# A change to a kernel

A Trainium2 kernel in raw Bass. Each change is traced through the code before it is run; then its result is given, and at the end why.

## The inputs

From the reference program:

~~~python
D_MODEL = 2048
BATCH = 1
SEQ = 512
DEPTH = 1
DEC_BATCH = 8
DEC_SEQ = 8
PAST_LEN = 2048
PAGE_SIZE = 128
MIX_WIDTH = D_MODEL
ATTN_WIDTH = MIX_WIDTH // 2
CONV_DIM = MIX_WIDTH - ATTN_WIDTH
HEAD_DIM = 64
N_HEADS = ATTN_WIDTH // HEAD_DIM
KV_HEADS = 4
Q_PER_KV = N_HEADS // KV_HEADS
KV_WIDTH = KV_HEADS * HEAD_DIM
N_BRANCH = 3
BLOCK = 64
N_SEL = 16
WINDOW = 512
CONV_W = 3
D_FF = 4 * D_MODEL
ALPHA = (2.0 * DEPTH) ** 0.25
BETA = (8.0 * DEPTH) ** -0.25
LN_EPS = 1e-5
Q_BLOCK = 32
NEG = -1e30
FORCED_SCORE = 1e9
PROJ_SPLITS = (ATTN_WIDTH, 2 * KV_WIDTH, 2 * KV_WIDTH, 2 * KV_WIDTH, N_HEADS * N_BRANCH, CONV_DIM, CONV_DIM, CONV_DIM)
PROJ_WIDTH = sum(PROJ_SPLITS)
kernel_name = 'nsa_shortconv_hymba_deepnorm_step'
_drawn_inputs = setup_inputs
def setup_inputs(seed: int = 0) -> dict:
    key = jax.random.key(seed)
    ks = jax.random.split(key, 20)
    nrm = jax.random.normal
    f32 = jnp.float32
    n_pages = PAST_LEN // PAGE_SIZE
    n_pool = (DEC_BATCH * n_pages * 5) // 4
    win_buf = min(WINDOW, PAST_LEN)
    page_table = jax.random.permutation(ks[6], n_pool)[:DEC_BATCH * n_pages].reshape(DEC_BATCH, n_pages).astype(jnp.int32)
    return {
        'x_prompt': nrm(ks[0], (BATCH, SEQ, D_MODEL), f32),
        'x_sample': nrm(ks[1], (DEC_BATCH, DEC_SEQ, D_MODEL), f32),
        'cache_cmp': nrm(ks[2], (DEPTH, n_pool, PAGE_SIZE, 2, KV_HEADS, HEAD_DIM), f32),
        'cache_slc': nrm(ks[3], (DEPTH, n_pool, PAGE_SIZE, 2, KV_HEADS, HEAD_DIM), f32),
        'cache_win': nrm(ks[4], (DEPTH, DEC_BATCH, win_buf, 2, KV_HEADS, HEAD_DIM), f32),
        'state_conv': nrm(ks[5], (DEPTH, DEC_BATCH, CONV_W - 1, CONV_DIM), f32),
        'page_table': page_table,
        'w_in': nrm(ks[7], (DEPTH, D_MODEL, PROJ_WIDTH), f32) * D_MODEL ** -0.5,
        'w_cmp_k': (1.0 + 0.1 * nrm(ks[8], (DEPTH, BLOCK, HEAD_DIM), f32)) / BLOCK,
        'w_cmp_v': (1.0 + 0.1 * nrm(ks[9], (DEPTH, BLOCK, HEAD_DIM), f32)) / BLOCK,
        'conv_w': nrm(ks[10], (DEPTH, CONV_W, CONV_DIM), f32) * CONV_W ** -0.5,
        'w_out': nrm(ks[11], (DEPTH, MIX_WIDTH, D_MODEL), f32) * (MIX_WIDTH ** -0.5 * BETA),
        'ln1_g': 1.0 + 0.02 * nrm(ks[12], (DEPTH, D_MODEL), f32),
        'ln1_b': 0.02 * nrm(ks[13], (DEPTH, D_MODEL), f32),
        'w_mlp1': nrm(ks[14], (DEPTH, D_MODEL, D_FF), f32) * D_MODEL ** -0.5,
        'w_mlp2': nrm(ks[15], (DEPTH, D_FF, D_MODEL), f32) * (D_FF ** -0.5 * BETA),
        'ln2_g': 1.0 + 0.02 * nrm(ks[16], (DEPTH, D_MODEL), f32),
        'ln2_b': 0.02 * nrm(ks[17], (DEPTH, D_MODEL), f32),
    }
def setup_inputs(seed=0):
    import zlib
    import numpy as np
    out = dict(_drawn_inputs(seed))
    spreads = {}
    factors = {'cache_cmp': 6.808,
     'cache_slc': 5.639,
     'w_cmp_k': 8.0,
     'w_cmp_v': 8.0,
     'ln1_g': 2.784,
     'ln1_b': 2.677,
     'ln2_g': 2.906,
     'ln2_b': 2.826}
    for name, (base, spread) in spreads.items():
        noise = np.random.default_rng([zlib.crc32(name.encode()), seed]).standard_normal(out[name].shape)
        drawn = base * np.exp(spread * noise) if base else spread * noise
        out[name] = jnp.asarray(drawn.astype(out[name].dtype))
    for name, factor in factors.items():
        out[name] = (out[name] * factor).astype(out[name].dtype)
    return out
~~~

## The kernel

This version passes the check below. Parts that the changes do not touch are left out, as marked.

~~~python
from contextlib import ExitStack
import numpy as np
import concourse.bass as bass
from concourse import mybir
ALU = mybir.AluOpType
ACT = mybir.ActivationFunctionType
AX = mybir.AxisListType
F32 = mybir.dt.float32
F32R = mybir.dt.float32r
I32 = mybir.dt.int32
U32 = mybir.dt.uint32
P = 128
D = 2048
TP = 512
NB, TS = 8, 8
TN = NB * TS
T = TP + TN
TH = T // 2
PAGE, NPAGE = 128, 16
PAST = PAGE * NPAGE
WIN = 512
HD = 64
G, R = 4, 4
BLK = 64
NBLK = PAST // BLK
PBLK = TP // BLK
NSEL = 16
FORCED = 3
CONV = 1024
FF = 8192
EPS = 1e-5
NEG = -1e30
SCALE = HD ** -0.5
ALPHA = 2.0 ** 0.25
KT = D // P
PT_TOK = TP // P
C_Q, C_KV, C_G, C_XIN = 0, 1024, 2560, 2608
C_BG, C_CG = C_XIN + CONV, C_XIN + 2 * CONV
NG = 3 * G * R
NKV = 12
KV_CMP, KV_SLC, KV_WIN = 0, 4, 8
NCONV = CONV // P
S_GATE = 0
S_CONV = 1
S_Q = S_CONV + 3 * NCONV
S_KV = S_Q + 8
S_OUT = S_KV + NKV
S_MLP = S_OUT + KT
CHUNK = 1024
NCHUNK = FF // CHUNK
CT = CHUNK // P
END = S_MLP + NCHUNK * 2 * CT
P_GROUPS = ((), (), (0,), (1, 2), (3, 4), (5,))
P_GROUPS_LAST = ((), (), (0,), (1,), (), (2, 3, 4, 5))
RAW_OUT_DMAS = 5
UNIT_TILE = (0, 0, 3, 3, 1, 1, 2, 2)
UNIT_HEAD = (0, 1, 0, 1, 0, 1, 0, 1)
GROW = 8
GSEQ = P * GROW
NGATH = NB * PAST // GSEQ
XU = 4 * (PT_TOK + 1)
UNITS = PT_TOK * G * R
ROWW = 2 * G * HD
class Chain:
    def __init__(self, eng, sem):
        self.eng, self.sem, self.n, self.loop = eng, sem, 0, 0
    def __call__(self, ins):
        ins.then_inc(self.sem, 1)
        self.n += 1
        return self
    def wait(self):
        self.eng.wait_ge(self.sem, self.loop + self.n)
    def turns(self, count, per_turn):
        start, outer = self.n, self.loop
        with self.eng.Fori(0, count) as i:
            self.loop = outer + i * per_turn
            yield i
            assert self.n == start + per_turn, (self.n - start, per_turn)
        self.n, self.loop = start + per_turn * count, outer
DMAS = [2] * S_OUT + [RAW_OUT_DMAS] * KT + [2] * (END - S_MLP)
def raw_in(s, pairs=0):
    fixed = 16 * sum(DMAS[x] for x in range(s + 1) if x % 2 == s % 2)
    return fixed + pairs * (16 * DMAS[s])
def build(nc, x_prompt, x_sample, cache_cmp, cache_slc, cache_win, state_conv, page_table, w_in, w_cmp_k,
# ... lines 85 to 88 left out
    with ctx:
        def sem(name):
            return ctx.enter_context(nc.semaphore(name))
        base = -(-nc.sbuf_base // 64) * 64
        W0 = base
        A0 = W0 + 6 * 8192
# ... lines 95 to 98 left out
        def at(name, offset, shape, dt=F32):
            return nc.alloc_sbuf_tensor_at(name, shape, dt, offset=offset)
        def const(name, shape, dt=F32):
            t = at(name, fixed[0], shape, dt)
            fixed[0] += -(-int(np.prod(shape[1:])) * 4 // 32) * 32
            assert fixed[0] <= nc.sbuf_usable_end, (name, fixed[0], nc.sbuf_usable_end)
            return t
        w_raw = [at(f"w_raw{i}", W0 + 8192 * i, [P, 2048]) for i in range(2)]
        w_hi = [at(f"w_hi{i}", W0 + 8192 * (2 + i), [P, 2048], F32R) for i in range(2)]
        w_lo = [at(f"w_lo{i}", W0 + 8192 * (4 + i), [P, 2048], F32R) for i in range(2)]
# ... lines 109 to 119 left out
        ZW = 2 + TP + NB * (2 + TS)
# ... lines 121 to 134 left out
        before = at("before", W0 + 47232, [P, TS])
# ... lines 136 to 150 left out
        vbd = at("vbd", X0 + 14080, [P, 2 * R, P])
        sc = at("sc", X0 + 18176, [P, PT_TOK, P])
        cbias = at("cbias", C0 + 6912, [P, PT_TOK, PBLK])
        st1 = at("st1", X0 + 20352, [P, PT_TOK * 16])
        st2 = at("st2", X0 + 20608, [P, PT_TOK * 16])
        pct = at("pct", X0 + 20864, [P, TP])
        ss = at("ss", X0 + 22912, [P, NB, NBLK])
        pg = at("pg", X0 + 23936, [P, NB, NBLK])
        vals = at("vals", X0 + 24960, [P, NB, 40])
        st3 = at("st3", X0 + 26304, [P, NB])
        st4 = at("st4", X0 + 26336, [P, NB])
        m8 = at("m8", X0 + 38656, [P, NB, 8])
        m5 = at("m5", X0 + 38912, [P, NB, 8])
        pcts = at("pcts", X0 + 26368, [NBLK, NB, P])
        vcs = at("vcs", X0 + 30464, [NBLK, NB, 2, P])
        pS = [at(f"pS{i}", X0 + 4096 * i, [P, 2, TP]) for i in range(4)]
        pT = [at(f"pT{i}", X0 + (16384, 20480, 65536)[i], [P, 8, P]) for i in range(3)]
        assert X0 + 65536 + 4096 <= B0
        pq = [at(f"pq{i}", X0 + 24576 + 2048 * i, [P, TP]) for i in range(2)]
        pst = [at(f"pst{i}", X0 + 28672 + 64 * i, [P, 3, 2]) for i in range(4)]
        NS_COLS = PAST + TS + WIN + TS
        sg = [at(f"sg{i}", X0 + 16384 * ((i + 2) % 4), [P, GROW, ROWW]) for i in range(4)]
        assert X0 + 65536 <= B0
        wb = [at(f"wb{i}", W0 + 8192 * (1 - i), [P, WIN // P, ROWW]) for i in range(2)]
        sS = [at("sS0", W0 + 16384, [P, NS_COLS]), at("sS1", B0, [P, NS_COLS])]
        vn = [at(f"vn{i}", B0 + 10304 + 2048 * i, [TS, 2, G * HD]) for i in range(2)]
        kT = [at(f"kT{i}", B0 + 14400 + 4096 * i, [P, 2, 512]) for i in range(2)]
        NPB = 22
        sT = at("sT", B0 + 22592, [P, NPB, P])
        sq_ = [at(f"qb{i}", B0 + 33856 + 1024 * i, [P, 2, P]) for i in range(2)]
        sst = [at(f"sst{i}", B0 + 35904 + 64 * i, [P, 3, 2]) for i in range(2)]
        o_sb = [at(f"o_sb{i}", B0 + 36224 + 512 * i, [P, P]) for i in range(2)]
        smx = [at(f"smx{i}", B0 + 36032 + 64 * i, [P, 8]) for i in range(2)]
        mix_hi = at("mix_hi", A0, [P, KT, T], F32R)
        mix_lo = at("mix_lo", A0 + KT * T * 4, [P, KT, T], F32R)
        h_hi = at("h_hi", A0, [P, KT, T], F32R)
        h_lo = at("h_lo", A0 + KT * T * 4, [P, KT, T], F32R)
        x_r = at("x_r", B0, [P, KT, T])
        h_t = at("h_t", C0, [P, KT, T])
        f_hi = at("f_hi", B0, [P, CT, T], F32R)
        f_lo = at("f_lo", B0 + CT * T * 4, [P, CT, T], F32R)
        Y0 = B0 + KT * T * 4
        sqr = [at(f"sqr{i}", Y0 + 2304 * i, [P, T]) for i in range(2)]
        rstd = at("rstd", Y0 + 4608, [P, T])
        rl = [at(f"rl{i}", Y0 + 2304 * i, [P, T]) for i in range(2)]
        fs = [at(f"fs{i}", Y0 + 4608 + 2304 * i, [P, T]) for i in range(2)]
        o_rows = [at(f"o_rows{i}", A0 + 8192 * i, [P, D]) for i in range(PT_TOK + 1)]
        ident = const("ident", [P, P])
        means = const("means", [P, P])
        sel8 = const("sel8", [P, P // GROW])
        pars = const("pars", [88, P])
        pars_t = const("pars_t", [P, 88])
        st_t = const("st_t", [P, NCONV, NB, 2])
        zlast = const("zlast", [P, NCONV, 2 + 2 * NB])
        pt_i = const("pt_i", [NPAGE // 2, 2 * NB], I32)
        pt_f = const("pt_f", [NPAGE // 2, 2 * NB])
        w_of = const("w_of", [NPAGE // 2, 1])
        spread = const("spread", [NPAGE // 2, P])
        p_of = const("p_of", [P, 1])
        idx = const("idx", [P, NGATH], U32)
        idx1 = [const(f"idx1{i}", [P, 1], U32) for i in range(4)]
        h_sum = const("h_sum", [P, T])
        w_rows = at("w_rows", A0 + 4096, [BLK, 4 * HD])
        wt = const("wt", [P, 2, BLK])
        LN1G, LN1B, LN2G, LN2B, CW = 0, KT, 2 * KT, 3 * KT, 4 * KT
        ps = ctx.enter_context(nc.psum_tensor("ps", [P, 8, 512], F32))
        def banks(a, n, cols):
            return ps[:, a:a + n, 0:cols]
        def flat(a, cols, rows=P):
            return ps[0:rows, a:a + 2, :].rearrange("p b c -> p (b c)")[:, 0:cols]
        x_dram = nc.dram_tensor("x_scratch", [P, KT * T], F32).ap()
# ... lines 222 to 230 left out
        s_hi, s_lo, s_gemm, s_acc = sem("s_hi"), sem("s_lo"), sem("s_gemm"), sem("s_acc")
# ... lines 232 to 248 left out
        s_mhi, s_mlo, s_xr = sem("s_mhi"), sem("s_mlo"), sem("s_xr")
# ... lines 250 to 257 left out
        def times_cmp(v, m):
            rows = gath[v][:, :, m * G * HD:(m + 1) * G * HD].rearrange("p j (g d) -> p j g d", g=G)
            return nc.vector.tensor_tensor(rows, rows, wcmp[:, m, :, :].unsqueeze(2).broadcast_to([P, GROW, G, HD]), ALU.mult)
        def fold_rows(v, half, out):
            g = gath[v]
            return nc.vector.tensor_tensor(out, g[:, 0:half, :], g[:, half:2 * half, :], ALU.add)
        @block.sync
        def _(sp):
            for row, ap in ((LN1G, ln1_g), (LN1B, ln1_b), (LN2G, ln2_g), (LN2B, ln2_b)):
                sp.dma_start(pars[row:row + KT, :], ap.rearrange("o (k p) -> (o k) p", p=P)).then_inc(s_par, 16)
            sp.dma_start(pars[CW:CW + 3 * NCONV, :], conv_w.rearrange("o j (c p) -> (o j c) p", p=P)).then_inc(s_par, 16)
            sp.dma_start(st_in[:, :], state_conv.rearrange("o b j n -> (o b j) n")).then_inc(s_par, 16)
            sp.dma_start(pt_i[:, :], page_table.rearrange("b (h w) -> w (b h)", w=NPAGE // 2),
                         allow_slow_non_contiguous=True).then_inc(s_par, 16)
            for m in range(4):
                sp.dma_start(w_rows[:, m * HD:(m + 1) * HD], (w_cmp_k, w_cmp_v)[m // 2][0]).then_inc(s_wr, 16)
            def load(s, halves, it=0):
                if s >= 2 or not isinstance(it, int):
                    sp.wait_ge(s_lo, s - 1 + it)
                for dst, src in halves:
                    sp.dma_start(dst, src).then_inc(s_w[s % 2], 16)
            def by_k(s, src):
                _, kt, n = src.shape
                dst = w_raw[s % 2][:, :].rearrange("p (k n) -> p k n", n=n)
                return [(dst[:, h:h + kt // 2, :], src[:, h:h + kt // 2, :]) for h in (0, kt // 2)]
            def q_halves(s, a, r):
                dst = w_raw[s % 2][:, :].rearrange("p (k gl n) -> p k gl n", gl=2, n=HD)
                return [(dst[:, :, gl, :], w_q_v[:, :, a, gl, r, :]) for gl in range(2)]
            def conv_cols(u, c):
                return w_in_v[:, :, bass.ds((C_XIN, C_CG, C_BG)[u] + c * P, P)]
            load(S_GATE, by_k(0, w_in_v[:, :, C_G:C_G + P]))
            for t in range(PT_TOK):
                sp.dma_start(x_rows[:, t, :], x_prompt[0, t * P:(t + 1) * P, :]).then_inc(s_x[t], 16)
            sp.dma_start(x_rows[0:TN, PT_TOK, :], x_sample.rearrange("b t d -> (b t) d")).then_inc(s_x[PT_TOK], 16)
            load(S_CONV, by_k(1, conv_cols(0, 0)))
            sp.wait_ge(s_tr, XU)
# ... lines 294 to 321 left out
            for m, out in ((KV_CMP, new_cmp_sample), (KV_SLC, new_slc_sample)):
                sp.dma_start(out[0].rearrange("b t c g d -> (b t) (c g d)"), kvn[0:TN, PT_TOK, m * P:m * P + ROWW]).then_inc(s_kvout, 16)
            sp.dma_start(new_win_sample[0].rearrange("b t c g d -> b t (c g d)")[:, WIN - TS:WIN, :],
                         kvn[0:TN, PT_TOK, KV_WIN * P:KV_WIN * P + ROWW]).then_inc(s_kvout, 16)
            keep_rows = WIN - TS
            sp.dma_start(new_win_sample[0].rearrange("b (x y) c g d -> x b (y c g d)", y=4)[0:keep_rows // 4],
# ... lines 328 to 334 left out
            def load_window(h, i):
                sp.wait_ge(t_pv, 6 * h + 6 + 12 * i)
                sp.dma_start(wb[h][:, :, :].rearrange("p j c -> p (j c)"),
                             win_rows[:, bass.ds(2 * i + h, 1), :].rearrange("p b x -> p (b x)")).then_inc(s_wb[h], 16)
                for m, rows in ((0, new_slc[:, :, 1, :]), (1, new_win[WIN - TS:WIN, :, 1, :])):
                    sp.dma_start(vn[h][:, m, :], rows[:, bass.ds(2 * i + h, 1), :].rearrange("t b x -> t (b x)")).then_inc(s_vn[h], 16)
# ... lines 341 to 345 left out
            def out_loads(s, i, u):
                n = bass.ds(i * (2 * P) + u * P, P)
                dst = w_raw[s % 2]
                loads = [(dst[gl * HD:(gl + 1) * HD, 0:CONV].rearrange("p (r a n) -> p r a n", r=R, a=2)[:, :, a, :],
                          w_att_v[a, gl][:, :, n]) for a in range(2) for gl in range(2)]
                return loads + [(dst[:, CONV:2 * CONV].rearrange("p (k n) -> p k n", n=P), w_cnv_v[:, :, n])]
# ... lines 352 to 354 left out
            load(S_OUT + 1, out_loads(S_OUT + 1, 0, 1))
            sp.dma_start(x_r[:, :, :].rearrange("p k t -> p (k t)"), x_dram).then_inc(s_xr, 16)
            with sp.Fori(1, KT // 2) as i:
                for u in range(2):
# ... lines 359 to 370 left out
            for n in range(XU):
# ... lines 372 to 374 left out
                if t < PT_TOK:
                    sp.dma_start(y_prompt[0, t * P:(t + 1) * P, cols], o_rows[t][:, cols]).then_inc(s_out, 16)
                else:
                    sp.dma_start(y_sample.rearrange("b t d -> (b t) d")[:, cols], o_rows[t][0:TN, cols]).then_inc(s_out, 16)
            sp.wait_ge(s_out, 16 * (1 + XU))
            sp.wait_ge(s_zout, 32)
        @block.gpsimd
        def _(pool):
# ... lines 383 to 408 left out
            def cmp_gather(i, v):
                slot = v % 2
                pool.wait_ge(s_gfree, 1 + v + 2 * i)
                nc.gpsimd.tensor_copy(idx1[slot][:, :], idx[:, bass.ds(2 * i + v, 1)]).then_inc(s_idx1, 1)
                pool.wait_ge(s_idx1, 1 + v + 2 * i)
                pool.sem_inc(s_asked, 1)
                nc.gpsimd.indirect_dma_start(
                    gath[slot][:, :, :].rearrange("p j c -> p (j c)"), None, cmp_rows,
                    bass.IndirectOffsetOnAxis(ap=idx1[slot][:, 0:1], axis=0)).then_inc(s_gath[slot], 16)
            with pool.Fori(0, NGATH // 2) as i:
                for v in range(2):
                    cmp_gather(i, v)
            pool.wait_ge(s_acc, 2 + S_Q)
            pc(nc.gpsimd.memset(tri[:, :, :], 1.0))
            pc(nc.gpsimd.memset(gexp[:, :, :], 0.0))
# ... lines 424 to 439 left out
            pool.sem_inc(s_mask, 1)
            pool.wait_ge(s_gemm, 2 + S_OUT)
            pool.wait_ge(s_cmpv, 2 + NB)
            pc(nc.gpsimd.tensor_copy(cmp_t[:, :, :, :].rearrange("p b m n -> p (b m n)"),
# ... lines 444 to 451 left out
            def seq_q(h, i):
                pool.wait_ge(t_qk, 6 * h + 6 + 12 * i)
                nc.gpsimd.tensor_copy(sq_[h][:, :, :], qbd[:, bass.ds(2 * i + h, 1), :, :].rearrange("p b a n -> p (b a) n")).then_inc(t_qb, 1)
            def seq_gather(h, i):
                for hh in range(2):
                    pool.wait_ge(t_pv, 6 * h + 2 * hh + 2 + 12 * i)
                    nc.gpsimd.tensor_copy(idx1[2 * h + hh][:, :], idx[:, bass.ds(4 * i + 2 * h + hh, 1)]).then_inc(t_i, 1)
                    pool.wait_ge(t_i, 2 * h + hh + 1 + 4 * i)
                    pool.sem_inc(s_asked, 1)
                    nc.gpsimd.indirect_dma_start(
                        sg[2 * h + hh][:, :, :].rearrange("p j c -> p (j c)"), None, slc_rows,
                        bass.IndirectOffsetOnAxis(ap=idx1[2 * h + hh][:, 0:1], axis=0)).then_inc(s_sg[2 * h + hh], 16)
# ... lines 464 to 474 left out
        def split_hi(act, s, pairs=0):
            act.wait_ge(s_w[s % 2], raw_in(s, pairs))
            act.wait_ge(s_gemm, s + 1 + 2 * pairs)
            nc.scalar.activation(w_hi[s % 2][:, :], w_raw[s % 2][:, :], ACT.Copy).then_inc(s_hi, 1)
        def split_lo(dve, s, pairs=0):
            dve.wait_ge(s_hi, s + 1 + 2 * pairs)
            nc.vector.tensor_tensor(w_lo[s % 2][:, :], w_raw[s % 2][:, :], w_hi[s % 2][:, :].bitcast(F32),
                                    ALU.subtract).then_inc(s_lo, 1)
        def acc(s):
            return banks(2 * (s % 2), 2, TH)
        def y_copy(eng, n):
            q, t = n // (PT_TOK + 1), n % (PT_TOK + 1)
            rows = P if t < PT_TOK else TN
            eng.wait_ge(o_tr, n + 1)
            dst, src = o_rows[t][0:rows, q * 512:(q + 1) * 512], ps[0:rows, n % 8, :]
            if n % 2:
                nc.scalar.activation(dst, src, ACT.Copy).then_inc(o_cp[1], 1)
            else:
                nc.vector.tensor_copy(dst, src).then_inc(o_cp[0], 1)
        @block.scalar
        def _(act):
            split_hi(act, S_GATE)
            def x_parts_act(t, n, q):
                act.wait_ge(s_tr, 4 * t + q + 1)
                src = ps[:, q, :].rearrange("p (k c) -> p k c", c=P)[:, :, 0:n]
                cols = bass.ds(t * P, n)
                if q < 3:
                    nc.scalar.activation(x_t[:, 4 * q:4 * q + 4, cols], src, ACT.Copy).then_inc(s_xt, 1)
                nc.scalar.activation(x_hi[:, 4 * q:4 * q + 4, cols], src, ACT.Copy).then_inc(s_xhi, 1)
            with act.Fori(0, PT_TOK) as t:
                for q in range(4):
# ... lines 506 to 530 left out
            for j in range(2 * R):
                act.wait_ge(s_one, 11 + j)
                nc.scalar.activation(mix[:, j, 0:TP], ps[:, j % 4, :], ACT.Copy).then_inc(s_a, 1)
            def p_exp(u, r):
                act.wait_ge(s_mx, u + 3 + 16 * r)
                st, n = pst[u % 4], (UNIT_TILE[u % 8] + 1) * P
                for br in range(2):
                    last = nc.scalar.activation(pS[u % 4][:, br, 0:n], pS[u % 4][:, br, 0:n], ACT.Exp,
                                                bias=st[:, 0, br:br + 1], scale=-1.0, accum_out=st[:, 1, br:br + 1])
                last.then_inc(s_ex, 1)
            def p_q(a, r):
                nc.scalar.activation(pq[a][:, :], q_t[:, bass.ds(r, 1), a, 0:TP].rearrange("p r t -> p (r t)"), ACT.Copy, scale=SCALE).then_inc(s_q, 1)
            def p_act(r, last):
                for u in range(16):
                    nk = UNIT_TILE[u % 8] + 1
                    act.wait_ge(s_pt_, u + 5 + 16 * r)
                    act.wait_ge(s_pv, max(u, 2) + 16 * r)
                    nc.scalar.activation(pT[u % 3][:, 0:2 * nk, :].rearrange("p x q -> p (x q)"), flat(4, 2 * nk * P), ACT.Copy).then_inc(s_pe, 1)
                    if u + 2 < 16 or not last:
                        p_exp(u + 2, r)
                    if u in (7, 13) and not last:
                        act.wait_ge(s_qk, 1 + (8 if u == 7 else 16) + 16 * r)
                        p_q(u // 13, r + 1)
# ... lines 554 to 562 left out
            def k_copy(h, i, c):
                act.wait_ge(t_kt, 5 * h + c + 1 + 10 * i)
                act.wait_ge(t_qk, 6 * h + (10, 11, 13, 14, 15)[c] + 12 * i)
                kp = (h + c) % 2
                nc.scalar.activation(kT[kp][:, :, :], banks(2 * kp, 2, 512), ACT.Copy).then_inc(t_ke, 1)
            def s_exp(h, i):
                act.wait_ge(t_mx, h + 1 + 2 * i)
                for br, (c0, c1) in enumerate(((0, PAST + TS), (PAST + TS, NS_COLS))):
                    last = nc.scalar.activation(sS[h][:, c0:c1], sS[h][:, c0:c1], ACT.Exp,
                                                bias=sst[h][:, 0, br:br + 1], accum_out=sst[h][:, 1, br:br + 1])
                    last.then_inc(t_ex, 1)
            def p_copy(h, i, g):
                act.wait_ge(t_pt, 12 + 6 * h + g + 1 + 12 * i)
                act.wait_ge(t_pv, 6 * h + g + 7 + 12 * i)
                bank = 5 + 2 * (g % 2)
                if g < 5:
                    nc.scalar.activation(sT[:, 4 * g:4 * g + 4, :].rearrange("p x q -> p (x q)"), ps[:, bank, :], ACT.Copy).then_inc(t_pe, 1)
                else:
                    nc.scalar.activation(sT[0:TS, 20:22, :].rearrange("p x q -> p (x q)"), ps[0:TS, bank, 0:2 * P], ACT.Copy).then_inc(t_pe, 1)
            def o_copy(h, i):
                act.wait_ge(t_pv, 12 + 6 * h + 6 + 12 * i)
                nc.scalar.activation(o_sb[h][:, :], ps[:, 6, 0:P], ACT.Copy).then_inc(t_oc, 1)
# ... lines 585 to 635 left out
            def hidden_act(s, v, c, i):
                act.wait_ge(s_gemm, s + 3 + 16 * c + 2 * i)
                act.wait_ge(f_f, v + 1 + 8 * c + 2 * i)
                nc.scalar.activation(rl[v][:, :].rearrange("p (h t) -> p h t", h=2), acc(s), ACT.Relu).then_inc(f_rl, 1)
                act.wait_ge(f_f, 2 + v + 1 + 8 * c + 2 * i)
                nc.scalar.activation(f_hi[:, bass.ds(2 * i + v, 1), :], fs[v][:, :], ACT.Copy).then_inc(f_h, 1)
            def chunk_act(c, last):
                with act.Fori(0, CT // 2) as i:
                    for u in range(2):
                        hidden_act(S_MLP + u, u, c, i)
                        split_hi(act, S_MLP + u + 2, 8 * c + i)
                with act.Fori(0, CT // 2 - last) as i:
                    for u in range(2):
                        split_hi(act, S_MLP + CT + u + 2, 8 * c + i)
# ... lines 650 to 656 left out
        def _(dve):
# ... lines 658 to 673 left out
            def x_lo_part(t, n, q):
                src = ps[:, q, :].rearrange("p (k c) -> p k c", c=P)[:, :, 0:n]
                cols = bass.ds(t * P, n)
                dve.wait_ge(s_xhi, 4 * t + q + 1)
                if q == 3:
                    nc.vector.tensor_copy(x_t[:, 4 * q:4 * q + 4, cols], src).then_inc(s_xtd, 1)
                nc.vector.tensor_tensor(x_lo[:, 4 * q:4 * q + 4, cols], src,
                                        x_hi[:, 4 * q:4 * q + 4, cols].bitcast(F32), ALU.subtract).then_inc(s_xlo, 1)
            with dve.Fori(0, PT_TOK) as t:
                for q in range(4):
# ... lines 684 to 687 left out
            def pieces(s):
                a = acc(s)
                return [(a[:, 0, :], 0), (a[:, 1, 0:TP - TH], TH), (a[:, 1, TP - TH:TH], TP)]
            def done(s, it=0):
                dve.wait_ge(s_gemm, s + 3 + it)
            dve.wait_ge(s_xsave, 16)
            dve.wait_ge(s_xlo, XU)
            dc(nc.vector.memset(zpad[:, 0:2], 0.0))
            done(S_GATE)
            nc.vector.tensor_copy(gates0[0:NG, :].rearrange("p (h t) -> p h t", h=2), acc(S_GATE)[0:NG, :, :]).then_inc(s_gate, 1)
            dve.wait_ge(s_gate, 1)
            dve.sem_inc(s_acc, 1)
            def sample(ap, lo, n):
                return ap[:, 2 + TP:2 + TP + NB * (2 + TS)].rearrange("p (b t) -> p b t", b=NB)[:, :, lo:lo + n]
            def fir_sample():
                return fir[:, 2 + TP:2 + TP + NB * (2 + TS)].rearrange("p (b t) -> p b t", b=NB)[:, :, 0:TS]
            def conv_xin(s, it):
                done(s, it)
                dc(nc.vector.tensor_copy(xin[:, :].rearrange("p (h t) -> p h t", h=2), acc(s)))
                dc.wait()
                dve.sem_inc(s_acc, 1)
            def conv_z(s, it, c):
                done(s, it)
                for src, t0 in pieces(s):
# ... lines 712 to 723 left out
                for j in range(2):
                    dc.wait()
                    dc(nc.vector.scalar_tensor_tensor(fir[:, 0:ZW - 2], zpad[:, j:j + ZW - 2], taps[j], fir[:, 0:ZW - 2], ALU.mult, ALU.add))
            def conv_y(s, it, c):
                done(s, it)
                dc.wait()
                out = mix[:, bass.ds(NCONV + c, 1), :].rearrange("p c t -> p (c t)")
                for src, t0 in pieces(s):
                    if t0 < TP:
                        dc(nc.vector.tensor_tensor(out[:, t0:t0 + src.shape[1]], src, fir[:, t0:t0 + src.shape[1]], ALU.mult))
                    else:
                        dc(nc.vector.tensor_tensor(out[:, TP:T].rearrange("p (b t) -> p b t", b=NB),
                                                   src.rearrange("p (b t) -> p b t", b=NB), fir_sample(), ALU.mult))
                dc.wait()
                dve.sem_inc(s_acc, 1)
# ... lines 739 to 751 left out
            def keep_cmp(i, h):
                dve.wait_ge(s_sel, 2 + 2 * h + 2 + 4 * i)
                nc.vector.tensor_copy(cmp_t0[:, bass.ds(2 * i + h, 1), :, :].rearrange("p b m n -> p (b m n)"),
                                      ps[:, 4 + h, 0:4 * NBLK]).then_inc(s_cmpv, 1)
            dve.wait_ge(s_wcmp, 32)
            split_lo(dve, S_CONV + 1)
            for i in dc.turns(NCONV // 2, 42):
                for u in range(6):
# ... lines 760 to 771 left out
                    if u == 5:
                        keep_cmp(i, 1)
            def keep(dst, s, it):
                done(s, it)
                nc.vector.tensor_copy(dst.rearrange("p (h t) -> p h t", h=2), acc(s)).then_inc(s_acc, 1)
            with dve.Fori(0, R) as r:
                for a in range(2):
# ... lines 779 to 782 left out
            def keep_pair(i):
                for u in range(2):
                    keep(kv_t[:, bass.ds(2 * i + u, 1), :].rearrange("p r t -> p (r t)"), S_KV + u, 2 * i)
                    split_lo(dve, S_KV + u + 2, i)
            for m in range(2):
                keep_pair(m)
                dve.wait_ge(s_acc, 2 + S_KV + 2 * m + 2)
                rows = kv_t[:, KV_CMP + 2 * m:KV_CMP + 2 * m + 2, 0:TP].rearrange("p a (n l) -> p a n l", l=BLK)
                dc(nc.vector.tensor_tensor(tmp[:, :, :, :], rows, wt[:, m, :].unsqueeze(1).unsqueeze(1).broadcast_to([P, 2, PBLK, BLK]), ALU.mult))
# ... lines 792 to 873 left out
            dc.wait()
            nc.vector.tensor_tensor(heads, heads, st1[:, :].unsqueeze(2).broadcast_to([P, PT_TOK * 16, PBLK]), ALU.mult).then_inc(s_b, 1)
            dve.wait_ge(s_a, 2)
            dc(nc.vector.tensor_reduce(st4[:, :], ss[:, :, :], AX.X, ALU.add))
            dc.wait()
            dc(nc.vector.reciprocal(st4[:, :], st4[:, :]))
            dc.wait()
            nc.vector.tensor_tensor(ss[:, :, :], ss[:, :, :], st4[:, :].unsqueeze(2).broadcast_to([P, NB, NBLK]), ALU.mult).then_inc(s_b, 1)
            dve.wait_ge(s_b, 7)
            nc.vector.tensor_tensor(pg[:, :, :], ss[:, :, :], gs[:, 0, :].unsqueeze(2).broadcast_to([P, NB, NBLK]), ALU.mult).then_inc(s_b, 1)
            dc(nc.vector.memset(vals[:, :, :], -1.0))
            dve.wait_ge(s_one, 8)
# ... lines 886 to 889 left out
            def each(op):
                for b in range(NB):
                    dc(op(b, vals[:, b, :]))
                dc.wait()
# ... lines 894 to 913 left out
            def p_scores(u, r):
                st, n = pst[u % 4], (UNIT_TILE[u % 8] + 1) * P
                dve.wait_ge(s_qk, u + 2 + 16 * r)
                dve.wait_ge(s_pt_, u + 1 + 16 * r)
                for br in range(2):
                    last = nc.vector.tensor_tensor_reduce(pS[u % 4][:, br, 0:n], ps[:, 2 * (u % 2) + br, 0:n], causal[:, TP - n:TP],
                                                          -1.0, 3e38, ALU.add, ALU.min, st[:, 0, br:br + 1])
                last.then_inc(s_mx, 1)
            def p_scale(u, r):
                i, st, n = UNIT_TILE[u % 8], pst[u % 4], (UNIT_TILE[u % 8] + 1) * P
                g = 2 * (u // 8) + UNIT_HEAD[u % 8]
                dve.wait_ge(s_ex, u + 1 + 16 * r)
                dc(nc.vector.reciprocal(st[:, 2, :], st[:, 1, :]))
                dc.wait()
                dc(nc.vector.tensor_tensor(st[:, 2, :], st[:, 2, :], gn[:, i, bass.ds(g * 12 + r * 3 + 1, 2)], ALU.mult))
                dc.wait()
                for br in range(2):
                    last = nc.vector.tensor_scalar(pS[u % 4][:, br, 0:n], pS[u % 4][:, br, 0:n], st[:, 2, br:br + 1], None, ALU.mult)
                last.then_inc(s_sc, 1)
            def p_out(a, r):
                dve.wait_ge(s_pv, 8 * a + 7 + 3 + 16 * r)
                tile = mix[:, bass.ds(2 * r + a, 1), 0:TP].rearrange("p j t -> p (j t)")
                nc.vector.tensor_tensor(tile, tile, ps[:, 6 + a, :], ALU.add).then_inc(s_of, 1)
            dve.sem_inc(s_mx, 2)
            dve.sem_inc(s_of, 2)
            def p_dve(r, last):
                for u in range(16):
                    p_scale(u, r)
                    if u + 2 < 16 or not last:
                        p_scores(u + 2, r)
                    if u == 10:
                        p_out(0, r)
                p_out(1, r)
# ... lines 947 to 966 left out
            def k_part_max(h, i, c):
                dve.wait_ge(t_se, 1 + 6 * h + c + 1 + 12 * i)
                parts = (((PAST, TS, 4), (PAST + TS + WIN, TS, 6)) if c == 5 else ((PAST + TS, WIN, 5),) if c == 4 else ((c * 512, 512, c),))
                for c0, n, slot in parts:
                    dc(nc.vector.tensor_reduce(smx[h][:, slot:slot + 1], sS[h][:, c0:c0 + n], AX.X, ALU.max))
            def k_max(h, i):
                dc.wait()
                for br, (c0, c1) in enumerate(((0, 5), (5, 7))):
                    last = nc.vector.tensor_reduce(sst[h][:, 0, br:br + 1], smx[h][:, c0:c1], AX.X, ALU.max, negate=True)
                last.then_inc(t_mx, 1)
            def s_scale(h, i):
                st = sst[h]
                for br in range(2):
# ... lines 980 to 984 left out
                    for c0 in (0, 512, 1024, 1536) if br == 0 else (PAST + TS,):
                        nc.vector.tensor_scalar(sS[h][:, c0:c0 + 512], sS[h][:, c0:c0 + 512], st[:, 2, br:br + 1], None, ALU.mult).then_inc(t_sc, 1)
                for br, c0 in enumerate((PAST, PAST + TS + WIN)):
                    last = nc.vector.tensor_scalar(sS[h][:, c0:c0 + TS], sS[h][:, c0:c0 + TS], st[:, 2, br:br + 1], None, ALU.mult)
                last.then_inc(t_sc, 1)
            def s_out_add(h, i):
                dve.wait_ge(t_ot, h + 1 + 2 * i)
                for gl in range(2):
                    half = slice(gl * HD, (gl + 1) * HD)
                    tile = mix[half, 0:2 * R, bass.ds(16 * i + TP + TS * h, TS)].rearrange("p (r a) t -> p a r t", a=2)
                    last = nc.vector.tensor_tensor(
                        tile, tile, ps[half, 6, P:2 * P].rearrange("p (a g r t) -> p g a r t", a=2, g=2, r=R)[:, gl], ALU.add)
                last.then_inc(t_of, 1)
            def dve_phase(k, p, place=None):
                for c in range(6 if k else 0):
                    k_scores(*k, c)
                    if p and c == 0:
                        s_scale(*p)
                    if c:
                        k_part_max(*k, c - 1)
                if k:
                    k_part_max(*k, 5)
                    k_max(*k)
                if place == "last K":
                    s_scale(*k)
                if place == "last P":
                    split_lo(dve, S_OUT)
                if p:
                    s_out_add(*p)
            dve.sem_inc(t_se, 1)
            dve.sem_inc(t_of, 1)
            dve.wait_ge(s_kvout, 16 * (3 * PT_TOK + 3))
            dve_phase((0, 0), None)
            for i in dc.turns(NB // 2 - 1, 22):
                dve_phase((1, i), (0, i))
                dve_phase((0, i + 1), (1, i))
            dve_phase((1, NB // 2 - 1), (0, NB // 2 - 1), "last K")
            dve_phase(None, (1, NB // 2 - 1), "last P")
            with dve.Fori(0, KT // 2) as i:
                for v in range(2):
                    k = bass.ds(2 * i + v, 1)
                    dve.wait_ge(s_mhi, v + 1 + 2 * i)
                    nc.vector.tensor_tensor(mix_lo[:, k, :], mix[:, k, :], mix_hi[:, k, :].bitcast(F32), ALU.subtract).then_inc(s_mlo, 1)
            split_lo(dve, S_OUT + 1)
            dve.wait_ge(s_xr, 16)
            def residual(s, i, u):
                done(s, 2 * i)
                k = bass.ds(2 * i + u, 1)
                nc.vector.scalar_tensor_tensor(h_t[:, k, :].rearrange("p k (h t) -> p (k h) t", h=2),
                                               x_r[:, k, :].rearrange("p k (h t) -> p (k h) t", h=2), ALPHA,
                                               acc(s), ALU.mult, ALU.add).then_inc(s_acc, 1)
            def clear_sum(turn):
                nc.vector.memset(h_sum[:, :], 0.0).then_inc(l_sum, 1)
            def add_up(s, it, turn, k):
                dve.wait_ge(s_acc, s + 3 + it)
                dve.wait_ge(l_sum, (KT + 1) * turn + 1 + k)
                nc.vector.tensor_tensor(h_sum[:, :], h_sum[:, :], h_t[:, bass.ds(k, 1), :].rearrange("p k t -> p (k t)"),
                                        ALU.add).then_inc(l_sum, 1)
            clear_sum(0)
            dve.wait_ge(s_mlo, KT)
            with dve.Fori(0, KT // 2) as i:
                for u in range(2):
                    residual(S_OUT + u, i, u)
                    add_up(S_OUT + u, 2 * i, 0, 2 * i + u)
                    split_lo(dve, S_OUT + u + 2, i)
            def norm_dve(turn, g0, split):
                dve.wait_ge(l_mean, turn + 1)
                with dve.Fori(0, KT // 2) as i:
                    for v in range(2):
                        k = bass.ds(2 * i + v, 1)
                        view = h_t[:, k, :].rearrange("p k (h t) -> p (k h) t", h=2)
                        nc.vector.tensor_tensor(view, view, banks(4, 2, TH), ALU.subtract).then_inc(l_sub, 1)
                dve.wait_ge(l_acc, 2 + KT * (turn + 1))
                nc.vector.tensor_scalar(rstd[:, :].rearrange("p (h t) -> p h t", h=2), banks(6, 2, TH), EPS, None, ALU.add).then_inc(l_eps, 1)
                dve.wait_ge(l_sd, turn + 1)
                nc.vector.reciprocal(rstd[:, :], rstd[:, :]).then_inc(l_eps, 1)
                dve.wait_ge(l_eps, 2 * turn + 2)
                def scale(k):
                    view = h_t[:, bass.ds(k, 1), :].rearrange("p k t -> p (k t)")
                    nc.vector.scalar_tensor_tensor(view, view, pars_t[:, bass.ds(g0 + k, 1)], rstd[:, :], ALU.mult, ALU.mult).then_inc(l_mul, 1)
                def low(k):
                    dve.wait_ge(l_aff, k + 1)
                    tile = bass.ds(k, 1)
                    nc.vector.tensor_tensor(h_lo[:, tile, :], h_t[:, tile, :], h_hi[:, tile, :].bitcast(F32), ALU.subtract).then_inc(l_lo, 1)
                scale(0)
                scale(1)
                with dve.Fori(0, KT // 2 - 1) as i:
                    for v in range(2):
                        scale(2 * i + v + 2)
                        if split:
                            low(2 * i + v)
                if split:
                    low(KT - 2)
                    low(KT - 1)
            norm_dve(0, LN1G, True)
            dve.sem_inc(f_f, 2)
            def hidden_dve(s, v, c, i):
                dve.wait_ge(f_rl, v + 1 + 8 * c + 2 * i)
                dve.wait_ge(f_l, v + 1 + 8 * c + 2 * i)
                nc.vector.scalar_tensor_tensor(fs[v][:, :].rearrange("p (h t) -> p h t", h=2), acc(s), 0.0,
                                               rl[v][:, :].rearrange("p (h t) -> p h t", h=2), ALU.max, ALU.mult).then_inc(f_f, 1)
                dve.wait_ge(f_f, 2 + v + 1 + 8 * c + 2 * i)
                dve.sem_inc(s_acc, 1)
                dve.wait_ge(f_h, v + 1 + 8 * c + 2 * i)
                nc.vector.tensor_tensor(f_lo[:, bass.ds(2 * i + v, 1), :].rearrange("p k t -> p (k t)"), fs[v][:, :],
                                        f_hi[:, bass.ds(2 * i + v, 1), :].rearrange("p k t -> p (k t)").bitcast(F32), ALU.subtract).then_inc(f_l, 1)
            def add_out(c, i, u, first):
                s = S_MLP + CT + u
                done(s, 16 * c + 2 * i)
                for j in range(2):
                    view = h_t[:, bass.ds(4 * i + 2 * u + j, 1), :].rearrange("p k (h t) -> p (k h) t", h=2)
                    part_ = banks(2 * (s % 2) + 4 * j, 2, TH)
                    if first:
                        ins = nc.vector.scalar_tensor_tensor(view, view, ALPHA, part_, ALU.mult, ALU.add)
                    else:
                        ins = nc.vector.tensor_tensor(view, view, part_, ALU.add)
                ins.then_inc(s_acc, 1)
            def chunk_dve(c, first=False, last=False):
                with dve.Fori(0, CT // 2) as i:
                    for u in range(2):
# ... lines 1105 to 1129 left out
        def _(pe):
# ... lines 1131 to 1142 left out
            for t in range(PT_TOK + 1):
                n = P if t < PT_TOK else TN
                pe.wait_ge(s_x[t], 16)
                for q in range(4):
# ... lines 1147 to 1150 left out
                    last.then_inc(s_tr, 1)
            def gemm(s, it, acts, kts=KT, tiles=1, n=P, ready=None, before=0):
                pe.wait_ge(s_lo, s + 1 + it)
                pe.wait_ge(s_acc, s + 1 + it)
                hi, lo = w_hi[s % 2], w_lo[s % 2]
                a_hi, a_lo = acts
                for j in range(tiles):
                    out = banks(2 * (s % 2) + 4 * j, 2, TH)
                    for k in range(kts):
                        if ready is not None and j == 0:
                            pe.wait_ge(ready, before + k + 1)
                        at_ = (k * tiles + j) * n
                        for m, (w, x) in enumerate(((hi, a_hi), (hi, a_lo), (lo, a_hi))):
                            for h in range(2):
                                last = nc.tensor.matmul(out[:, h, :], w[:, at_:at_ + n], x[:, k, h * TH:(h + 1) * TH],
                                                        start=(k == 0 and m == 0), stop=(k == kts - 1 and m == 2))
                last.then_inc(s_gemm, 1)
            pe.wait_ge(s_xlo, XU)
            x_parts = (x_hi, x_lo)
            gemm(S_GATE, 0, x_parts)
            def sum_blocks(i, v):
                pe.wait_ge(s_part, v + 1 + 4 * i)
                if v % 2 == 0:
                    pe.wait_ge(s_cmpv, v // 2 + 1 + 2 * i)
                for m in range(4):
                    o = m * NBLK + (v % 2) * (NBLK // 2)
                    last = nc.tensor.matmul(ps[:, 4 + v // 2, o:o + NBLK // 2], part[v % 2][:, m * P:(m + 1) * P],
                                            sel8[:, :], start=True, stop=True)
                last.then_inc(s_sel, 1)
# ... lines 1180 to 1191 left out
            with pe.Fori(0, NKV // 2) as i:
                for u in range(2):
                    gemm(S_KV + u, 2 * i, x_parts)
            pe.wait_ge(s_acc, 2 + S_OUT)
            pe.wait_ge(s_zlv, 1)
            for t in range(PT_TOK + 1):
# ... lines 1198 to 1255 left out
            def p_qk(j, r):
                a, n = j // 4 % 2, (UNIT_TILE[2 * j % 8] + 1) * P
                if j % 4 == 0:
                    pe.wait_ge(s_q, j // 4 + 1 + 2 * r)
                pe.wait_ge(s_mx, 2 * j + 2 + 16 * r)
                for br, kv in enumerate((KV_SLC, KV_WIN)):
                    for gl in range(2):
                        half = slice(gl * HD, (gl + 1) * HD)
                        last = nc.tensor.matmul(ps[:, 2 * gl + br, 0:n], pq[a][half, n - P:n], kv_t[half, kv + a, 0:n], start=True, stop=True)
                        if br == 1:
                            last.then_inc(s_qk, 1)
            def p_turn(u, r):
                nk = UNIT_TILE[u % 8] + 1
                pe.wait_ge(s_sc, u + 1 + 16 * r)
                pe.wait_ge(s_pe, u + 1 + 16 * r)
                for x in range(2 * nk):
                    br, kt = x // nk, x % nk
                    last = nc.tensor.transpose(ps[:, 4 + x // 4, (x % 4) * P:(x % 4 + 1) * P], pS[u % 4][:, br, kt * P:(kt + 1) * P], ident[:, :])
                last.then_inc(s_pt_, 1)
# ... lines 1275 to 1294 left out
            def p_pe(r, last):
                for j in range(8):
                    if j < 7 or not last:
                        p_qk(j + 1, r)
                    p_turn(2 * j, r)
                    if j:
                        p_pv(j - 1, r)
                    p_turn(2 * j + 1, r)
                p_pv(7, r)
# ... lines 1304 to 1307 left out
            def k_turn(h, i, c):
                pe.wait_ge(t_ke, 5 * h + c + 1 + 10 * i)
                if c in (0, 2):
                    pe.wait_ge(s_sg[2 * h + c // 2], 16 + 16 * i)
                if c == 4:
                    pe.wait_ge(s_wb[h], 16 + 16 * i)
                kp = (h + c) % 2
                for a in range(2):
                    for j in range(4):
                        src = sg[2 * h + c // 2][:, 4 * (c % 2) + j, a * P:(a + 1) * P] if c < 4 else wb[h][:, j, a * P:(a + 1) * P]
                        last = nc.tensor.transpose(ps[:, 2 * kp + a, j * P:(j + 1) * P], src, ident[:, :])
                last.then_inc(t_kt, 1)
# ... lines 1320 to 1334 left out
            def s_turn(h, i, g):
                pe.wait_ge(t_sc, 6 * h + g + 1 + 12 * i)
                pe.wait_ge(t_pe, 6 * h + g + 1 + 12 * i)
                bank = 5 + 2 * (g % 2)
                if g < 5:
                    for x in range(4):
                        c0 = (4 * g + x) * P + (TS if g == 4 else 0)
                        last = nc.tensor.transpose(ps[:, bank, x * P:(x + 1) * P], sS[h][:, c0:c0 + P], ident[:, :])
                else:
                    for m, c0 in enumerate((PAST, PAST + TS + WIN)):
                        last = nc.tensor.transpose(ps[0:TS, bank, m * P:(m + 1) * P], sS[h][:, c0:c0 + TS], ident[:, :])
                last.then_inc(t_pt, 1)
# ... lines 1347 to 1362 left out
                                                stop=(g == 5 and x == 1))
                last.then_inc(t_pv, 1)
            def o_turn(h, i):
                pe.wait_ge(t_oc, h + 1 + 2 * i)
                nc.tensor.transpose(ps[:, 6, P:2 * P], o_sb[h][:, :], ident[:, :]).then_inc(t_ot, 1)
            def pe_phase(k, p, place=None, o=None):
                for c, groups in enumerate(P_GROUPS_LAST if place == "last K" else P_GROUPS):
                    if k and c < 5:
                        k_turn(*k, c)
                    if o and c == 0:
                        o_turn(*o)
                    if k and c:
                        k_qk(*k, c - 1)
                    if place == "last K" and c == 5:
                        k_qk(*k, 5)
                    for g in groups if p else ():
                        s_turn(*p, g)
                        if g:
                            s_pvs(*p, g - 1)
                if k and place != "last K":
                    k_qk(*k, 5)
                if p:
                    s_pvs(*p, 5)
            def two_phases(i, before):
                pe_phase((1, i), (0, i), o=before)
                pe_phase((0, i + 1), (1, i), o=(0, i))
            pe_phase((0, 0), None)
            two_phases(0, None)
            with pe.Fori(1, NB // 2 - 1) as i:
                two_phases(i, (1, i - 1))
            pe_phase((1, NB // 2 - 1), (0, NB // 2 - 1), "last K", o=(1, NB // 2 - 2))
            pe_phase(None, (1, NB // 2 - 1), o=(0, NB // 2 - 1))
            o_turn(1, NB // 2 - 1)
            for u in range(2):
                gemm(S_OUT + u, 0, (mix_hi, mix_lo), ready=s_mlo)
            with pe.Fori(1, KT // 2) as i:
                for u in range(2):
                    gemm(S_OUT + u, 2 * i, (mix_hi, mix_lo))
            def norm_pe(turn, steps):
                pe.wait_ge(s_acc, 2 + steps)
                pe.wait_ge(l_sum, (KT + 1) * (turn + 1))
                for h in range(2):
                    last = nc.tensor.matmul(ps[:, 4 + h, 0:TH], means[:, :], h_sum[:, h * TH:(h + 1) * TH], start=True, stop=True)
                last.then_inc(l_mean, 1)
                for k in range(KT):
                    pe.wait_ge(l_sq, KT * turn + k + 1)
                    for h in range(2):
                        last = nc.tensor.matmul(ps[:, 6 + h, 0:TH], means[:, :], sqr[k % 2][:, h * TH:(h + 1) * TH], start=(k == 0), stop=(k == KT - 1))
                    last.then_inc(l_acc, 1)
            pe.sem_inc(l_acc, 2)
            norm_pe(0, S_MLP)
            def chunk_pe(c, first=False):
                if first:
                    for u in range(2):
                        gemm(S_MLP + u, 0, (h_hi, h_lo), ready=l_lo)
                with pe.Fori(1 if first else 0, CT // 2) as i:
                    for u in range(2):
                        gemm(S_MLP + u, 16 * c + 2 * i, (h_hi, h_lo))
                hidden = dict(acts=(f_hi, f_lo), kts=CT, tiles=2)
                gemm(S_MLP + CT, 16 * c, ready=f_l, before=2 + CT * c, **hidden)
                gemm(S_MLP + CT + 1, 16 * c, **hidden)
                with pe.Fori(1, CT // 2) as i:
                    for u in range(2):
                        gemm(S_MLP + CT + u, 16 * c + 2 * i, **hidden)
            chunk_pe(0, first=True)
            with pe.Fori(1, NCHUNK) as c:
                chunk_pe(c)
            norm_pe(1, END)
            for q in range(4):
                pe.wait_ge(l_aff, KT + 4 * q + 4)
                for t in range(PT_TOK + 1):
# ... lines 1434 to 1439 left out
_INS = ["x_prompt", "x_sample", "cache_cmp", "cache_slc", "cache_win", "state_conv", "page_table", "w_in",
        "w_cmp_k", "w_cmp_v", "conv_w", "w_out", "ln1_g", "ln1_b", "w_mlp1", "w_mlp2", "ln2_g", "ln2_b"]
_OUTS = [(1, TP, D), (NB, TS, D), (1, 1, TP, 2, G, HD), (1, 1, TP, 2, G, HD), (1, 1, TP, 2, G, HD), (1, 1, 2, CONV),
         (1, NB, TS, 2, G, HD), (1, NB, TS, 2, G, HD), (1, NB, WIN, 2, G, HD), (1, NB, 2, CONV)]
def kernel(**inputs):
# ... lines 1445 to 1448 left out
    for name in _INS:
        a = np.ascontiguousarray(inputs[name])
        arrays[f"in_{name}"] = a
        args.append(nc.dram_tensor(f"in_{name}", a.shape, mybir.dt.from_np(a.dtype), kind="ExternalInput").ap())
    for i, shape in enumerate(_OUTS):
        args.append(nc.dram_tensor(f"out_{i}", shape, F32, kind="ExternalOutput").ap())
# ... lines 1455 to 1458 left out
~~~

## The check

Each version is built for the chip and then run in the instruction-level simulator with its race detector on. The run must end, and the outputs must be finite and agree with the reference within bounds. A version can fail by a data race, a semaphore race, a deadlock, NaN or inf, wrong values, a read of memory that it has not written, or a refusal by the build. The simulator fills memory that was never written with NaN and refuses most reads of bytes that still belong to an earlier tile.

## Change 1, to the kernel above

~~~diff
--- before.py
+++ after.py
@@ -183,6 +183,7 @@
         smx = [at(f"smx{i}", B0 + 36032 + 64 * i, [P, 8]) for i in range(2)]
         mix_hi = at("mix_hi", A0, [P, KT, T], F32R)
         mix_lo = at("mix_lo", A0 + KT * T * 4, [P, KT, T], F32R)
+        mix_both = at("mix_both", A0, [P, 2, KT, T], F32R)
         h_hi = at("h_hi", A0, [P, KT, T], F32R)
         h_lo = at("h_lo", A0 + KT * T * 4, [P, KT, T], F32R)
         x_r = at("x_r", B0, [P, KT, T])
@@ -1030,9 +1031,12 @@
             def residual(s, i, u):
                 done(s, 2 * i)
                 k = bass.ds(2 * i + u, 1)
-                nc.vector.scalar_tensor_tensor(h_t[:, k, :].rearrange("p k (h t) -> p (k h) t", h=2),
-                                               x_r[:, k, :].rearrange("p k (h t) -> p (k h) t", h=2), ALPHA,
-                                               acc(s), ALU.mult, ALU.add).then_inc(s_acc, 1)
+                b = 2 * (s % 2)
+                row, src = h_t[:, k, :].rearrange("p k t -> p (k t)"), x_r[:, k, :].rearrange("p k t -> p (k t)")
+                nc.vector.scalar_tensor_tensor(row[:, 0:TP], src[:, 0:TP], ALPHA, ps[:, b, :], ALU.mult, ALU.add)
+                dc(nc.vector.scalar_tensor_tensor(row[:, TP:T], src[:, TP:T], ALPHA, ps[:, b + 1, 0:TN], ALU.mult, ALU.add))
+                dc.wait()
+                nc.vector.tensor_tensor(row[:, TP:T], row[:, TP:T], ps[:, b + 1, TN:2 * TN], ALU.add).then_inc(s_acc, 1)
             def clear_sum(turn):
                 nc.vector.memset(h_sum[:, :], 0.0).then_inc(l_sum, 1)
             def add_up(s, it, turn, k):
@@ -1042,7 +1046,7 @@
                                         ALU.add).then_inc(l_sum, 1)
             clear_sum(0)
             dve.wait_ge(s_mlo, KT)
-            with dve.Fori(0, KT // 2) as i:
+            for i in dc.turns(KT // 2, 2):
                 for u in range(2):
                     residual(S_OUT + u, i, u)
                     add_up(S_OUT + u, 2 * i, 0, 2 * i + u)
@@ -1393,11 +1397,26 @@
             pe_phase((1, NB // 2 - 1), (0, NB // 2 - 1), "last K", o=(1, NB // 2 - 2))
             pe_phase(None, (1, NB // 2 - 1), o=(0, NB // 2 - 1))
             o_turn(1, NB // 2 - 1)
+            def gemm_out(s, it, ready=None):
+                pe.wait_ge(s_lo, s + 1 + it)
+                pe.wait_ge(s_acc, s + 1 + it)
+                hi, lo = w_hi[s % 2], w_lo[s % 2]
+                b = 2 * (s % 2)
+                for k in range(KT):
+                    if ready is not None:
+                        pe.wait_ge(ready, k + 1)
+                    cols = slice(k * P, (k + 1) * P)
+                    for m, (w, x) in enumerate(((hi, mix_hi), (hi, mix_lo), (lo, mix_hi))):
+                        nc.tensor.matmul(ps[:, b, :], w[:, cols], x[:, k, 0:TP], start=(k == 0 and m == 0), stop=(k == KT - 1 and m == 2))
+                    nc.tensor.matmul(ps[:, b + 1, 0:2 * TN].rearrange("p (x t) -> p x t", x=2), hi[:, cols], mix_both[:, :, k, TP:T],
+                                     start=(k == 0), stop=False)
+                    last = nc.tensor.matmul(ps[:, b + 1, TN:2 * TN], lo[:, cols], mix_hi[:, k, TP:T], start=False, stop=(k == KT - 1))
+                last.then_inc(s_gemm, 1)
             for u in range(2):
-                gemm(S_OUT + u, 0, (mix_hi, mix_lo), ready=s_mlo)
+                gemm_out(S_OUT + u, 0, ready=s_mlo)
             with pe.Fori(1, KT // 2) as i:
                 for u in range(2):
-                    gemm(S_OUT + u, 2 * i, (mix_hi, mix_lo))
+                    gemm_out(S_OUT + u, 2 * i)
             def norm_pe(turn, steps):
                 pe.wait_ge(s_acc, 2 + steps)
                 pe.wait_ge(l_sum, (KT + 1) * (turn + 1))
~~~

### Trace

1. Hunks in order.
 - Hunk 1 adds the name `mix_both` at `A0`, shape [128, 2, 16, 576], F32R.
 - Hunk 2 rewrites `residual`: three vector instructions, reading bank `b = 2 * (s % 2)` in full and bank `b + 1` columns 0:128, with one `dc` increment and one `dc.wait()`.
 - Hunk 3 changes the loop to `dc.turns(KT // 2, 2)`.
 - Hunk 4 adds `gemm_out` and uses it in place of `gemm` for all 16 output tiles. It touches `s_lo`, `s_acc`, `s_mlo`, `s_gemm` and banks 0 to 3.

2. Address of `mix_both`. One plane is 16 × 576 × 4 = 36864 bytes per partition. `mix_hi` is at `A0` and `mix_lo` at `A0 + KT * T * 4` = `A0 + 36864`. Plane 0 of `mix_both` is therefore exactly `mix_hi`, and plane 1 exactly `mix_lo`. No byte beyond the old pair is claimed, so space does not change.

3. Who writes `mix_both` before it is read? Nothing writes under that name. The bytes are written as `mix_hi` (F32R) and `mix_lo` (F32R, by the vector `subtract`). The tensors are placed at fixed addresses, so the bytes are the same physical bytes and their format is F32R in all three names. For tile k, the vector engine waits `s_mhi` for that tile and increments `s_mlo` on the write of `mix_lo`. PE waits `pe.wait_ge(ready, k + 1)`, which covers `mix_lo` directly and `mix_hi` through the vector wait.

4. The strided read `mix_both[:, :, k, TP:T]` covers two runs of 64, 9216 elements apart. During the first `gemm_out`, later tiles of both planes are still being written. Does the read touch them? The two runs lie in tile k of plane 0 and tile k of plane 1 only; tile k+1 is at least 512 elements past either run. A detector that took bounding ranges would see an overlap, but `q_halves` already issues two unordered loads into interleaved runs of one `w_raw` slot, which such a detector would reject. No shared byte remains.

5. Operand legality on PE. `ps[:, b, :]` has 512 fp32 columns, one whole bank, which is the Trainium skill's limit for a matmul output. The moving operand is [128, 512], also at the limit. The second output is 128 columns in bank `b + 1`, viewed [128, 2, 64], matching the moving shape. The step 9216 fits a 16-bit field. The weight slice `k * P:(k + 1) * P` equals the old `at_ = (k * tiles + j) * n` with tiles 1 and n 128.

6. Accumulation bits. In bank `b`, `start` is true only at k=0, m=0, and the remaining 47 matmuls add over the same 512 columns. In bank `b + 1` at k=0, the hi matmul starts the group and sets bits on columns 0:128. The lo matmul on columns 64:128 has `start=False`, so it adds. For k=1 to 15 both add. The Trainium skill's PSUM page has a start clear only the bank holding the output, so the start in bank `b` leaves bank `b + 1` alone and the reverse. There is one start per bank per tile, so no group's bits are cleared midway.

7. Columns 0:64 of bank `b + 1` never see a matmul with `stop=True`; only the final lo matmul on 64:128 has it. Does that leave the read invalid? By the same page `last_mm` behaves as 0x0 and a synchronised read of a partial sum is allowed. The values are complete because the hi matmul of k=15 precedes the lo one that increments `s_gemm`, and matmuls complete in program order. What a builder might demand of the flag is not shown.

8. Arithmetic. Columns 0:64 hold hi·x_hi for the sample tokens; columns 64:128 hold hi·x_lo plus lo·x_hi. `residual` forms ALPHA·x plus columns 0:64, then adds 64:128. The result has the same three products as before. Prompt columns 0:512 take ALPHA·x plus bank `b`. 512 + 64 = 576 covers the row.

9. Banks at the change from attention. `S_OUT` = 1 + 24 + 8 + 12 = 45, so the first tile uses banks 2 and 3, the second banks 0 and 1. The bank `b` write now reaches columns 288:512, which `k_copy` reads. Could one of those reads still be open? The first matmul waits `s_mlo` ≥ 1, which the vector engine raises after all its phases, including the last `s_out_add`. That needs `t_ot`, hence the last softmax, hence the scores and the key copies before them. `k_scores` is partly left out, but it is vector work queued earlier. `p_copy`, `o_copy` and `s_out_add` use banks 5 to 7.

10. Semaphore values. Tile 45 has PE wait `s_lo` ≥ 46 and `s_acc` ≥ 46, as before. `done(45, 0)` waits `s_gemm` ≥ 48, and `gemm_out` increments once per call on its final matmul. `residual` raises `s_acc` once, to 48 for the first tile. PE's third tile (s=45, it=2) waits `s_acc` ≥ 48, so banks 2 and 3 are overwritten only after the last of the three vector reads. A middle trip, i=4, u=0: PE waits 54 and `done` waits 56. At i=7, u=1, PE waits 46 + 1 + 14 = 61, which is the increment of tile index 13. Counts agree.

11. Vector ordering. The third instruction reads and rewrites `row[:, TP:T]`, written by the second; `dc` counts the second and `dc.wait()` stands between. The first carries no increment. Is it complete when `add_up` reads the row? The vector queue is strict FIFO, but FIFO alone is not visibility. The later increment of the third instruction comes behind the awaited second, with two instructions after the first write; `add_up` waits `s_acc` ≥ s + 3 + it, which is that third increment. `p_scale` and `add_out` likewise publish several writes by the last one.

12. `dc.turns(8, 2)`: two `residual` calls per trip, one `dc` call each, so the assertion `start + per_turn` holds. In trip i the first wait is for start + 2i + 1, the second start + 2i + 2, plus the outer count. After the loop `n` advances by 16, matching 16 increments. `add_up`, `clear_sum` and `split_lo` do not use `dc`.

13. Vector operands. Each instruction has one PSUM input and at most one SBUF tensor input, all starting at partition 0, with fp32 output to SBUF. Slicing a rearranged dynamic row is done in `conv_y` already. The tile `x_r` is waited for by `s_xr`.

14. Weighing. The riskiest new access is the two-plane read through `mix_both` while later tiles are being written; `pe.wait_ge(ready, k + 1)` closes it. Smaller doubts are the missing stop on columns 0:64 and the alias never written by its own name. Neither yields a shown fault, so the forecast is that the version passes.

Verdict before the run: it passes the check (chance of passing: 82 in 100).

### Result

The version read memory that it had not written, or went out of bounds.

~~~text
RuntimeError: Attempt to read data for sbuf tensor mix_both_148 (id: 105) accessed memory that's potentially conflicting with
  - mix_hi_146 (line 100, 
~~~

## Trying a fix

The message, cut after `mix_hi_146 (line 100, `, refuses a read through `mix_both` because its bytes conflict with `mix_hi`. Step 3 found the name never written but accepted it because the addresses agree. The bytes are filled as `mix_hi` (likely by ScalarE, in left-out lines) and as `mix_lo` by the `ALU.subtract`. The added `mix_both = at(...)` is a third allocation that no instruction writes, so when `gemm_out` reads `mix_both[:, :, k, TP:T]` both planes still belong to other tensors. Waiting on `s_mlo` orders time, not ownership. A repair must put writes and reads in one tensor. Making `mix_hi` and `mix_lo` views of `mix_both` covers every writer, printed or not, and keeps the two-plane matmul. No other printed line reads through `mix_both`.

~~~diff
--- before.py
+++ after.py
@@ -182,7 +182,6 @@
         o_sb = [at(f"o_sb{i}", B0 + 36224 + 512 * i, [P, P]) for i in range(2)]
         smx = [at(f"smx{i}", B0 + 36032 + 64 * i, [P, 8]) for i in range(2)]
-        mix_hi = at("mix_hi", A0, [P, KT, T], F32R)
-        mix_lo = at("mix_lo", A0 + KT * T * 4, [P, KT, T], F32R)
         mix_both = at("mix_both", A0, [P, 2, KT, T], F32R)
+        mix_hi, mix_lo = mix_both[:, 0, :, :], mix_both[:, 1, :, :]
         h_hi = at("h_hi", A0, [P, KT, T], F32R)
         h_lo = at("h_lo", A0 + KT * T * 4, [P, KT, T], F32R)
~~~

Every write and read of the pair now goes through one tensor, so the first write makes the bytes its own and the two-plane read meets no foreign owner. Addresses, space and counts stay the same. New risks: left-out lines may need a tensor rather than a view, and unordered writes of later tiles now share a tensor with the strided read. The missing stop on columns 0:64 may have been hidden. These weigh less than the closed fault. Chance of passing: 77 in 100.

The patched version passed the check.

The pass confirms that the left-out writers accept views and that the missing stop on columns 0:64 does not fail this check. It does not show that a chip would have met the fault, and the patched version was not run on one. The patch only quiets the check: the same bytes are written and read in the same order. It gives up no overlap and no part of the change, and adds no wait.

## Why change 1 failed

The deciding rule comes from the stated check, which refuses most reads of bytes that still belong to an earlier tile. It goes by tensor, not by address. Before the change `gemm` read the planes as `mix_hi` and `mix_lo`, the names under which they were written. By the code, only the checker objects: all three names are F32R, and `pe.wait_ge(ready, k + 1)` on `s_mlo` orders the data.

The trace in hindsight. Step 3 is the wrong step. It asked who writes `mix_both`, answered "Nothing writes under that name", then set the point aside because they are "the same physical bytes". Step 14 repeated the doubt and dropped it.

The three `at(...)` lines, the sole use of `mix_both` as a read, and the write `mix_lo[:, k, :]` showed the failure before the run. Other tensors that share an address, such as `h_lo` at the address of `mix_lo`, have a name of their own that is written: `h_lo` is filled in `low`.

Step 4 also holds a false distance: the run `TP:T` ends where tile k + 1 begins, so the gap is zero, not "at least 512 elements". The ranges are still disjoint. Step 9 calls `k_scores` "partly left out", but only its call is printed and none of its definition.

To carry over. When a change adds a second fixed-address tensor over bytes that are written under other names, check that each read uses the tensor that was written or a slice of it, because this checker assigns ownership by tensor and not by address.
